# A change to a kernel

A Trainium2 kernel in raw Bass. Each change is traced through the code before it is run; then its result is given, and at the end why.

## The inputs

From the reference program:

~~~python
D_MODEL = 1024
BATCH = 1
SEQ = 256
DEPTH = 1
GRID_W = 64
CTX_LEN = 256
N_DA_HEADS = 4
DA_HEAD_DIM = 64
DA_V_DIM = 2 * DA_HEAD_DIM
QK_WIDTH = N_DA_HEADS * 2 * DA_HEAD_DIM
ATTN_WIDTH = N_DA_HEADS * DA_V_DIM
N_FOURIER_GROUPS = 4
FOURIER_GROUP_DIM = 128
FOURIER_WIDTH = N_FOURIER_GROUPS * FOURIER_GROUP_DIM
MIX_WIDTH = ATTN_WIDTH + FOURIER_WIDTH
IN_PROJ_WIDTH = 2 * QK_WIDTH + ATTN_WIDTH + FOURIER_WIDTH
ROPE_THETA = 10000.0
ROPE_AXIS_DIM = DA_HEAD_DIM // 2
Q_BLOCK = 128
N_GROUPS = 4
EXPERTS_PER_GROUP = 8
N_EXPERTS = N_GROUPS * EXPERTS_PER_GROUP
TOP_K = 2
D_EXPERT = 512
MOE_BLOCK = 128
N_MOD = 6
EPS = 1e-6
DEPTH_2 = 2
N_MIXERS = 4
D_FF = 2816
REL_BUCKETS = 32
REL_MAX_DIST = 2048
REL_HEADS = 8
A_HEADS = 8
A_HEAD_DIM = D_MODEL // A_HEADS
IDX_HEADS = 8
IDX_DIM = 64
TOPK_MAX = 256
A_SPLITS = (D_MODEL, 2 * D_MODEL, 3 * D_MODEL,
            3 * D_MODEL + IDX_HEADS * IDX_DIM,
            3 * D_MODEL + IDX_HEADS * IDX_DIM + IDX_DIM)
def setup_inputs(seed=0):
    out = dict(first_inputs(seed))
    for name, value in second_inputs(seed + 1).items():
        if name != "x":
            out[name + "_2"] = value
    return out
def setup_inputs(seed=0):
    import zlib
    import numpy as np
    out = dict(_drawn_inputs(seed))
    spreads = {}
    factors = {'g_mix_norm': 2.755,
     'lambda_q1': 3.524,
     'lambda_k1': 5.768,
     'g_subln': 3.322,
     'b_router_group': 5.204,
     'b_router_expert': 5.559,
     'b_b_in_2': 3.993,
     'b_ln_g_2': 3.439,
     'b_ln_b_2': 8.0,
     'g_ffn_norm': 3.057,
     'b_b_sp_2': 3.297}
    for name, (base, spread) in spreads.items():
        noise = np.random.default_rng([zlib.crc32(name.encode()), seed]).standard_normal(out[name].shape)
        drawn = base * np.exp(spread * noise) if base else spread * noise
        out[name] = __import__('jax').numpy.asarray(drawn.astype(out[name].dtype))
    for name, factor in factors.items():
        out[name] = (out[name] * factor).astype(out[name].dtype)
    return out
~~~

## The kernel

This version passes the check below. Parts that the changes do not touch are left out, as marked.

~~~python
import math
from contextlib import ExitStack
import numpy as np
import concourse.bass as bass
from concourse import mybir
ALU = mybir.AluOpType
ACT = mybir.ActivationFunctionType
F32 = mybir.dt.float32
F32R = mybir.dt.float32r
AX_X = mybir.AxisListType.X
P = 128
D = 1024
KT = D // P
T = 256
# ... lines 15 to 17 left out
UW = 256
# ... lines 19 to 21 left out
HEADS1, HD1 = 4, 64
NE, DE = 32, 512
SLOTS = 64
NP = NE // 2
EX_RING = 12
EX_UNIT = 2048
TAKES = SLOTS
FF = 2816
FFC = FF // UW
HEADS2 = 8
TOPK = 64
BH = 3072
BT = BH // P
BGROUPS = 8
LAMBDA_INIT = 0.8 - 0.6 * math.exp(-0.3 * 0)
FAR = -1.0e38
TAKEN = -3.0e38
ADA_GROUPS = 4
CONSTS = {}
_at = 0
# ... lines 42 to 48 stand in the diff
FIRST = CONSTS["ones"][1]
U_ADA1 = 0
U_IN = U_ADA1 + 8
U_ADA2 = U_IN + 8
U_OUT = U_ADA2 + 16
U_MOE = U_OUT + 4
U_F = [U_MOE]
U_A = U_F[0] + 3 * FFC
U_AOUT = U_A + 15
U_F.append(U_AOUT + 4)
U_F.append(U_F[1] + 3 * FFC)
U_B = U_F[2] + 3 * FFC
U_BOUT = U_B + 24
U_F.append(U_BOUT + 12)
C_F = [i * FFC for i in range(4)]
C_H = [0, FFC, 2 * FFC, 3 * FFC + 12]
C_HB = 3 * FFC
LOOP = 4
N_UNITS = U_F[3] + 3 * FFC
def gate_unit(u0, ch):
# ... lines 69 to 77 left out
def constants():
    c = np.zeros((P, NCONST), np.float64)
    def put(name, a):
        lo, _ = CONSTS[name]
        c[:a.shape[0], lo:lo + a.shape[1]] = a
    p = np.arange(P)
    put("ident", np.eye(P))
    put("ones", np.ones((P, P)))
    put("flip", np.eye(P)[::-1])
    rot = np.zeros((P, P))
# ... lines 88 to 92 left out
    put("rot", rot)
    tok = np.arange(T)
    inv = (np.float32(10000.0) ** (-np.arange(0, 32, 2, dtype=np.float32) / np.float32(32))).astype(np.float32)
    pos = np.stack([tok // 64, tok % 64]).astype(np.float32)
    ang = (pos[(p % 64) // 32] * inv[(p % 32) % 16][:, None]).astype(np.float32)
    put("cos", np.cos(ang.astype(np.float64)))
    put("sin", np.sin(ang.astype(np.float64)))
    n = np.outer(tok, tok) % T
    cn, sn = np.cos(2 * np.pi * n / T), np.sin(2 * np.pi * n / T)
    for t in range(TT):
        lo = CONSTS["dft_cos"][0] + t * T
        c[:, lo:lo + T] = cn[t * P:(t + 1) * P]
        lo = CONSTS["dft_sin"][0] + t * T
        c[:, lo:lo + T] = sn[t * P:(t + 1) * P]
    m = np.outer(p, p) % P
    put("dft_ccos", np.cos(2 * np.pi * m / P) / math.sqrt(T * P))
    put("dft_csin", -np.sin(2 * np.pi * m / P) / math.sqrt(T * P))
    for t in range(TT):
        lo = CONSTS["causal"][0] + t * T
        c[:, lo:lo + T] = np.where(tok[None, :] <= (t * P + p)[:, None], 0.0, FAR)
    dist = np.maximum(T - 1 - np.arange(512), 0)
    large = 16 + (np.log(np.maximum(dist, 1).astype(np.float32) / np.float32(16)) / np.float32(math.log(2048 / 16))
                  * np.float32(16)).astype(np.int32)
    bucket = np.where(dist < 16, dist, np.minimum(large, 31))
    put("buckets", (np.arange(32)[:, None] == bucket[None, :]).astype(np.float64))
    sel = np.zeros((P, 8))
    for g in range(ADA_GROUPS):
        sel[32 * g, 2 * g] = sel[32 * g + 1, 2 * g + 1] = 1.0
    put("sel", sel)
# ... lines 122 to 127 stand in the diff
          w_router_expert, b_router_expert, w_gate, w_up, w_down, g_final, norm_g_2, final_g_2,
          ffn_w_in_2, ffn_w_out_2, rel_table_2, a_w_in_2, a_w_out_2, b_w_in_2, b_b_in_2, b_ln_g_2,
          b_ln_b_2, b_w_sp_2, b_b_sp_2, b_w_out_2, consts, out):
    stack = ExitStack()
    with stack:
        def sb(name, shape, dt=F32):
            return stack.enter_context(nc.sbuf_tensor(name, shape, dt))
        def sem(name):
            return stack.enter_context(nc.semaphore(name))
        ring = sb("ring", [P, RING, KT * UW])
        xT = sb("xT", [P, KT, T])
        scr = sb("scr", [P, KT * T])
        hT = scr[:, :].rearrange("p (k t) -> p k t", k=KT)
        split_at = nc.sbuf_base
        w_hi, w_lo = sb("w_hi", [P, SPLIT, KT * UW], F32R), sb("w_lo", [P, SPLIT, KT * UW], F32R)
        h_at = nc.sbuf_base
        h_hi, h_lo = sb("h_hi", [P, KT, T], F32R), sb("h_lo", [P, KT, T], F32R)
        hid_at = nc.sbuf_base
        hid_hi, hid_lo = sb("hid_hi", [P, 2, 2, T], F32R), sb("hid_lo", [P, 2, 2, T], F32R)
        gated_at = nc.sbuf_base
        gated = sb("gated", [P, 6 * 512])
# ... lines 149 to 154 stand in the diff
        acc = stack.enter_context(nc.psum_tensor("acc", [P, KT, T], F32))
        wk = stack.enter_context(nc.psum_tensor("wk", [P, 4, 512], F32))
        accf = acc[:, :, :].rearrange("p k t -> p (k t)")
        def const(name):
            lo, hi = CONSTS[name]
            return con[:, lo:hi]
        sel = const("sel")
        ident, ones, rot, flip = const("ident"), const("ones"), const("rot"), const("flip")
        cosT, sinT = const("cos"), const("sin")
        dft_cos = const("dft_cos").rearrange("p (t n) -> p t n", t=TT)
        dft_sin = const("dft_sin").rearrange("p (t n) -> p t n", t=TT)
        dft_ccos, dft_csin = const("dft_ccos"), const("dft_csin")
        causal = const("causal").rearrange("p (t n) -> p t n", t=TT)
        buckets = const("buckets")
        groups = const("groups")
        before, slots = const("before"), const("slots")
        used = [0]
        def area(n, at=None):
            if at is None:
# ... lines 174 to 176 left out
            return arena[:, at:at + n]
# ... lines 178 to 211 left out
        std = sb("std", [P, T + TT])
# ... lines 213 to 230 left out
        sq_ready, ss_ready, std_ready = sem("sq_ready"), sem("ss_ready"), sem("std_ready")
# ... lines 232 to 241 left out
        sc_ps, max_ready, exp_ready, attn_ready = (sem("sc_ps"), sem("max_ready"), sem("exp_ready"),
                                                   sem("attn_ready"))
        at_ps, at_ready, pv_ps, pv_ready = sem("at_ps"), sem("at_ready"), sem("pv_ps"), sem("pv_ready")
        sub_sq, sub_ss, sub_std, sub_done = sem("sub_sq"), sem("sub_ss"), sem("sub_std"), sem("sub_done")
        resid_ready, bank_whole = sem("resid_ready"), sem("bank_whole")
        rt_ps, rt_sb, rt_max, rt_exp, rt_g = sem("rt_ps"), sem("rt_sb"), sem("rt_max"), sem("rt_exp"), sem("rt_g")
        gt_ps, gt_sb, gt_out, gates_in = sem("gt_ps"), sem("gt_sb"), sem("gt_out"), sem("gates_in")
        silu_ready, hidden_ready, tail_in = sem("silu_ready"), sem("hidden_ready"), sem("tail_in")
        h2_ps, h2_ready, rank_ps, rank_ready = sem("h2_ps"), sem("h2_ready"), sem("rank_ps"), sem("rank_ready")
        ex_in = [sem(f"ex_in{j}") for j in range(EX_RING)]
        ex_done, pick_ready = sem("ex_done"), sem("pick_ready")
        xg_ps, xg_ready = sem("xg_ps"), sem("xg_ready")
        ex_silu, ex_hidden, turned_ps, turned_ready = (sem("ex_silu"), sem("ex_hidden"), sem("turned_ps"),
                                                       sem("turned_ready"))
        y0_ps, y_ready = sem("y0_ps"), sem("y_ready")
        spread_ps, spread_ready, spread_done = sem("spread_ps"), sem("spread_ready"), sem("spread_done")
        fb_in, fb_up, fb_silu, fb_mul, fb_hidden, fb_down = (sem("fb_in"), sem("fb_up"), sem("fb_silu"),
                                                             sem("fb_mul"), sem("fb_hidden"), sem("fb_down"))
        bias_in = sem("bias_in")
        rel_used, mask_ready = sem("rel_used"), sem("mask_ready")
# ... lines 262 to 267 stand in the diff
        ln_mean, ln_var, ln_std, ln_ready = sem("ln_mean"), sem("ln_var"), sem("ln_std"), sem("ln_ready")
        first_closed = sem("first_closed")
        sp_ps, sp_done = sem("sp_ps"), sem("sp_done")
        fin_ps, fin_sb, out_done = sem("fin_ps"), sem("fin_sb"), sem("out_done")
        reldist_dram = nc.dram_tensor("reldist_dram", (HEADS2, 512), F32, kind="Internal").ap()
        gates_dram = nc.dram_tensor("gates_dram", (NE, T), F32, kind="Internal").ap()
        base1 = area(8192)
        x_rows, c_rows = base1[:, 0:2048], base1[:, 2048:4096]
        cT = base1[:, 4096:6144].rearrange("p (k t) -> p k t", k=KT)
        hcT = base1[:, 6144:8192].rearrange("p (k t) -> p k t", k=KT)
        x_rows = x_rows.rearrange("p (a d) -> p a d", a=TT)
        c_rows = c_rows.rearrange("p (a d) -> p a d", a=TT)
        prob = base1[:, 0:2048].rearrange("p (b m k) -> p b m k", b=2, m=2)
        attn = base1[:, 2048:3072].rearrange("p (b k) -> p b k", b=2)
        attnT = base1[:, 3072:5120].rearrange("p (b k t) -> p b k t", b=2, k=4)
        heads_o = base1[:, 5120:6144].rearrange("p (h t) -> p h t", h=4)
        dft_sb = base1[:, 6144:8192].rearrange("p (g a n) -> p g a n", g=4, a=2)
        mixT = area(2048).rearrange("p (k t) -> p k t", k=KT)
        raw = mixT
        qT = area(1024).rearrange("p (k t) -> p k t", k=4)
# ... lines 288 to 294 left out
        gates = arena[:, 0:NE * T].rearrange("p (e t) -> p e t", e=NE)
        lg = arena[:, 8192:8264].rearrange("p (t n) -> p t n", t=2)
        rt = arena[:, 8264:8264 + 512]
        gT = arena[:, 8800:9056]
        fb_w = arena[:, 11648:17792].rearrange("p (w n) -> p w n", w=3)
# ... lines 300 to 311 left out
        def ex_slot(j):
# ... lines 313 to 317 left out
            return arena[:, at:at + EX_UNIT]
# ... lines 319 to 324 left out
        flag = stack.enter_context(nc.sbuf_tensor("flag", [P, 1], mybir.dt.int32))
        used[0] = 0
        qA = area(2048).rearrange("p (k t) -> p k t", k=8)
        kA = area(2048).rearrange("p (k t) -> p k t", k=8)
        vA = area(2048).rearrange("p (k f) -> p k f", k=2)
        qiA = area(1024).rearrange("p (k t) -> p k t", k=4)
        kiA = area(256)
        wiA = area(16).rearrange("p (t h) -> p t h", t=2)
        bias = area(3072).rearrange("p (h j) -> p h j", h=8)
        score = area(512).rearrange("p (t k) -> p t k", t=2)
        amask = area(512).rearrange("p (t k) -> p t k", t=2)
        relb = area(1024).rearrange("p (b k) -> p b k", b=2)
        lgA = area(1024).rearrange("p (b t k) -> p b t k", b=2, t=2)
        prA = area(1024).rearrange("p (b t k) -> p b t k", b=2, t=2)
        ptA = area(1024).rearrange("p (b k t) -> p b k t", b=2, k=2)
        mixA = area(2048).rearrange("p (k t) -> p k t", k=8)
        top8 = area(16).rearrange("p (t k) -> p t k", t=2)
        stA = area(64)
        used[0] = 0
        uB = area(6144).rearrange("p (k t) -> p k t", k=BT)
        vB = area(6144).rearrange("p (t f) -> p t f", t=2)
        wspT = area(1024).rearrange("p (g t) -> p g t", g=8)
# ... lines 347 to 353 stand in the diff
        sil = gated[:, 0:1024].rearrange("p (b m t) -> p b m t", b=2, m=2)
        hid = gated[:, 1024:2048].rearrange("p (b m t) -> p b m t", b=2, m=2)
        spb = scr[:, 0:512].rearrange("p (j t k) -> p j t k", j=2, t=2)
        ropea = scr[:, 0:1024].rearrange("p (b k t) -> p b k t", b=2, k=2)
        ropeb = scr[:, 1024:2048].rearrange("p (b k t) -> p b k t", b=2, k=2)
        stdh, rstdh = gated[:, 0:1024], gated[:, 1024:2048]
        nmax, nbias, sums, rsum = (sm(16).rearrange("p (s m) -> p s m", m=2) for _ in range(4))
        reltab = sb("reltab", [32, HEADS2])
        reldist = gated[0:HEADS2, 0:512]
        rstd_ctx, std_ctx = gated[:, 1024:1024 + T], gated[:, 1280:1280 + T]
        mod_rows = gated[:, 2048:2560]
        rows2d = lambda v: v.rearrange("(r q) -> r q", q=P)
        ROWS = [(rows1[0:48, :], rows2d(b_ada[0])), (rows1[48:56, :], rows2d(g_mix_norm[0])),
                (rows1[56:64, :], rows2d(g_ffn_norm[0])), (rows1[64:72, :], rows2d(g_final)),
                (rows1[72:120, :], norm_g_2.rearrange("l n (r q) -> (l n r) q", q=P)),
                (rows1[120:128, :], rows2d(final_g_2)),
                (rows2[0:24, :], rows2d(b_b_in_2[0, 0:BH])), (rows2[24:48, :], rows2d(b_ln_g_2[0])),
                (rows2[48:72, :], rows2d(b_ln_b_2[0])), (rows2[72:73, :], g_subln),
                (rows3[0:1, :], lambda_q1), (rows3[1:2, :], lambda_q2),
# ... lines 373 to 382 left out
        ada_v = w_ada[0].rearrange("(k p) (b f) -> b k p f", p=P, f=KT * UW)
        in_v = w_in[0].rearrange("(k p) (u f) -> u p k f", p=P, f=UW)
        out_v = w_out[0].rearrange("(k p) (u f) -> u p k f", p=P, f=UW)
        gate_v = w_gate[0].rearrange("e (k p) (u f) -> u e p k f", p=P, f=UW)
        up_v = w_up[0].rearrange("e (k p) (u f) -> u e p k f", p=P, f=UW)
# ... lines 388 to 391 left out
        ffin_v = [ffn_w_in_2[i // 2, i % 2].rearrange("(k p) (u f) -> u p k f", p=P, f=UW) for i in range(4)]
        ffout_v = [ffn_w_out_2[i // 2, i % 2].rearrange("(u k p) f -> u p k f", p=P, k=2) for i in range(4)]
        aout_v = a_w_out_2[0].rearrange("(k p) (u f) -> u p k f", p=P, f=UW)
        ain_v = a_w_in_2[0].rearrange("(k p) f -> p k f", p=P)
        bin_v = b_w_in_2[0].rearrange("(k p) (u f) -> u p k f", p=P, f=UW)
        bout_v = b_w_out_2[0].rearrange("(u k p) f -> u p k f", p=P, k=2)
        A_UNITS = [3072, 3328, 3584] + [UW * u for u in range(12)]
        def slot_cols(u, w=UW):
# ... lines 400 to 402 left out
        fin = arena[:, 0:2048]
        sq2 = arena[:, 0:2048]
        std3, rstd3 = arena[:, 2048:2048 + T], arena[:, 2560:2560 + T]
        mix_hi = nc.alloc_sbuf_tensor_at("mix_hi", [P, KT, T], F32R, offset=gated_at)
        mix_lo = nc.alloc_sbuf_tensor_at("mix_lo", [P, KT, T], F32R, offset=hid_at)
        u_scaled_sb = nc.alloc_sbuf_tensor_at("u_scaled_sb", [P, 2, 2, T], F32, offset=hid_at)
        def halves(hi, v, w=UW, rows=False):
# ... lines 410 to 415 left out
        def split_high(v, i=None):
            if v >= split_of(N_UNITS):
                return
            u, n = unit_of(v), KT * (136 if v == TAIL else UW)
# ... lines 420 to 425 left out
            nc.scalar.activation(w_hi[:, v % SPLIT, 0:n], ring[:, u % RING, 0:n], ACT.Copy).then_inc(w_hi_ready, 1)
        def split_low(v, i=None, eng=nc.vector):
            if v >= split_of(N_UNITS):
                return
            u, n = unit_of(v), KT * (136 if v == TAIL else UW)
# ... lines 431 to 435 left out
        block = stack.enter_context(nc.Block())
# ... lines 437 to 447 left out
        def _(sp):
# ... lines 449 to 528 left out
            for a, lo in enumerate(A_UNITS):
# ... lines 530 to 535 left out
                else:
                    fetch(u, slot_cols(u), ain_v[:, :, lo:lo + UW])
# ... lines 538 to 554 left out
        def _(pe):
# ... lines 556 to 592 left out
            def first_rows3(dst, v, fresh):
                wh, wl = halves(w_hi, v), halves(w_lo, v)
                for t in range(TT):
                    r = slice(t * P, (t + 1) * P)
                    for k in range(KT):
                        if t == 0:
                            pe.wait_ge(h_hi_ready, fresh + k + 1)
                        mm(dst[:, t * UW:(t + 1) * UW], h_hi[:, k, r], wh[:, k, :], start=t == 0 and k == 0, stop=False,
                           skip_group_check=True)
                        mm(dst[:, t * UW:(t + 1) * UW], h_hi[:, k, r], wl[:, k, :], start=False, stop=False,
                           skip_group_check=True)
                for t in range(TT):
                    r = slice(t * P, (t + 1) * P)
                    for k in range(KT):
                        if t == 0:
                            pe.wait_ge(h_lo_ready, fresh + k + 1)
                        last = mm(dst[:, t * UW:(t + 1) * UW], h_lo[:, k, r], wh[:, k, :], start=False, stop=False,
                                  skip_group_check=True)
                return last
            def project_rows3(dst, v, close_row=None, closes=True):
                wh, wl = halves(w_hi, v), halves(w_lo, v)
                for t in range(TT):
                    r = slice(t * P, (t + 1) * P)
                    for k in range(KT):
                        last = triple(dst[:, t * UW:(t + 1) * UW], (h_hi[:, k, r], h_lo[:, k, r]),
# ... lines 618 to 627 left out
            def project_rows(dst, w, src):
                for t in range(TT):
                    for k in range(KT):
                        last = mm(dst[:, t * UW:(t + 1) * UW], src[:, k, t * P:(t + 1) * P], w[:, k, :],
# ... lines 632 to 699 left out
            pe.wait_ge(std_ready, 1)
# ... lines 701 to 730 left out
            for r in range(4):
                pe.wait_ge(grp_out, r + 1)
                if r == 0:
                    pe.wait_ge(std_ready, 2)
# ... lines 735 to 845 left out
            mm(wk[:, 3, 0:NE], before, chosen[0], start=True, stop=True)
            mm(wk[:, 3, NE:2 * NE], ones, chosen[0], start=True, stop=False)
            mm(wk[:, 3, NE:2 * NE], before, chosen[1], start=False, stop=True)
# ... lines 849 to 873 left out
            def expert_pair(p, i):
# ... lines 875 to 881 left out
                for s in range(4):
                    both_in(s)
                    for q in range(4):
                        k = 4 * (s % 2) + q
                        for j in range(2):
                            own = slice(j * SLOTS, (j + 1) * SLOTS)
# ... lines 888 to 900 left out
                for s in range(2):
                    both_in(4 + s)
                    for half in range(2):
                        for f in range(2):
                            for j in range(2):
                                own = slice(j * SLOTS, (j + 1) * SLOTS)
# ... lines 907 to 954 left out
            def swiglu(u0, c0, ch0, n, j_norm, before_last=None):
                fresh = KT * (j_norm + 1)
                def gate_up(u, ch, i):
                    for j in range(2):
# ... lines 959 to 964 left out
                        elif ch == 1 and i is None:
                            pe.wait_ge(std_ready, j_norm + 4)
# ... lines 967 to 1019 left out
            pe.wait_ge(std_ready, 5)
# ... lines 1021 to 1063 left out
                    last = mm(o, vA[:, k, h * P:(h + 1) * P], ptA[:, h % 2, k, :], start=(k == 0), stop=(k == 1))
                last.then_inc(apv_ps, 1)
            a_scores(0)
            a_scores(1)
            for h in range(HEADS2):
                if h + 2 < HEADS2:
                    a_scores(h + 2)
                a_turn(h)
                if h >= 1:
                    a_values(h - 1)
            a_values(HEADS2 - 1)
            pe.wait_ge(mix_lo_ready, 2 + HEADS2)
            for a in range(4):
                last = project3(accf[:, a * 512:(a + 1) * 512], split(U_AOUT + a), src=(mix_hi, mix_lo))
                last.then_inc(unit_done, 1)
            feed(1, 2)
            def turn_wsp():
                pe.wait_ge(wsp_masked, 1)
                for gr in range(BGROUPS):
                    last = nc.tensor.transpose(wkf[:, 4 + gr // 2, (gr % 2) * P:(gr % 2 + 1) * P], wsp[:, gr, :], ident)
# ... lines 1084 to 1090 stand in the diff
                v = split(U_B + a)
                if a == 0:
                    pe.wait_ge(wsp_ready, 1)
                first_banks.append(b)
                if a == 0:
                    return first_rows3(b, v, 5 * KT)
                return project_rows3(b, v, closes=False)
            for a in range(3):
                n = g[0]
                pe.wait_ge(grp_out, n - 3)
                open_rows(wk[:, n % 4, :], a).then_inc(unit_done, 1)
# ... lines 1102 to 1109 stand in the diff
                last.then_inc(first_closed, 1)
            for j in range(2):
                last = mm(accf[:, j * 512:(j + 1) * 512], ones,
                          wspT[:, 4 * j:4 * j + 4, :].rearrange("p g t -> p (g t)"), start=True, stop=True)
            last.then_inc(w1_ps, 1)
            for a in range(3, 12):
                v = split(U_B + a)
                group(lambda b: project_rows3(b, v, lambda b, t: close_row(b, t, a)), ends_unit=True)
            for a in range(12, 24):
                v = split(U_B + a)
                group(lambda b: project3(b, v), ends_unit=True)
            pe.wait_ge(ln_ready, 2)
            pe.wait_ge(grp_out, g[0])
            def spatial(q):
                if q >= 4:
                    pe.wait_ge(sp_done, q - 3)
                for j in range(2):
                    f = 2 * q + j
                    for t in range(TT):
                        last = mm(wk[:, q % 4, j * T + t * P:j * T + (t + 1) * P], vB[:, t, f * P:(f + 1) * P],
# ... lines 1130 to 1149 left out
        def _(act):
            chain = [0]
            def link(ins):
                chain[0] += 1
                ins.then_inc(act_step, 1)
                act.wait_ge(act_step, chain[0])
# ... lines 1156 to 1165 left out
            A(cols[:, 0:P], accf[:, 16:16 + P], ACT.Copy).then_inc(cols_ready, 1)
            A(cols[:, P + 16:P + NR2], accf[:, 16 + P:NR2 + P], ACT.Copy).then_inc(cols_ready, 1)
            A(lam_cols[0:64, :], accf[0:64, 256:260], ACT.Copy).then_inc(cols_ready, 1)
            def mod_row(b, done, bank):
# ... lines 1170 to 1172 left out
                A(mod_rows, accf[:, bank * 512:(bank + 1) * 512], ACT.Copy).then_inc(modrow_ready, 1)
# ... lines 1174 to 1178 left out
            def root(n, ps, dst=std):
                act.wait_ge(ss_ready, n + 1)
                A(dst[:, 0:T], ps, ACT.Sqrt, bias=eps_col, scale=1.0 / D).then_inc(std_ready, 1)
# ... lines 1182 to 1192 left out
            def fold(j, gcol, before=lambda c: None):
                for c in range(4):
                    before(c)
                    act.wait_ge(resid_ready, 4 * (j + 1) + c + 1)
                    for k in (2 * c, 2 * c + 1):
                        A(h_hi[:, k, :], xT[:, k, :], ACT.Copy, scale=gcol[:, k:k + 1]).then_inc(h_hi_ready, 1)
# ... lines 1199 to 1203 left out
            def fold_root(j, bank):
# ... lines 1205 to 1208 left out
                A(std[:, 0:n], wk[:, bank, 0:n], ACT.Sqrt, bias=eps_col if j else eps2_col, scale=1.0 / D).then_inc(std_ready, 1)
# ... lines 1210 to 1215 left out
            A(w_hi[:, 0, 0:KT * UW // 2], ring[:, U_IN % RING, 0:KT * UW // 2], ACT.Copy).then_inc(first_hi, 1)
# ... lines 1217 to 1223 left out
            A(w_hi[:, 0, KT * UW // 2:], ring[:, U_IN % RING, KT * UW // 2:], ACT.Copy).then_inc(w_hi_ready, 1)
# ... lines 1225 to 1237 left out
            def take(dst, unit=None, two=False, scale=1.0):
                b = bank(unit)
                A(dst, b.rearrange("p (k t) -> p k t", k=2) if two else b, ACT.Copy, scale=scale).then_inc(grp_out, 1)
# ... lines 1241 to 1244 left out
            for c in range(4):
                last = A(cT[:, 2 * c:2 * c + 2, :].rearrange("p k t -> p (k t)"), accf[:, c * 512:(c + 1) * 512], ACT.Copy)
# ... lines 1247 to 1259 left out
            A(reldist[:, :], accf[0:HEADS2, 512:1024], ACT.Copy).then_inc(reldist_sb, 1)
# ... lines 1261 to 1265 left out
            for j in range(2):
                take(vv[:, 2:4, j * UW:(j + 1) * UW], two=True)
                take(vv[:, 0:2, j * UW:(j + 1) * UW], U_IN + 4 + j, two=True)
                if j == 0:
                    split_high(7)
            for j in range(2):
                take(ff[:, :, j * UW:(j + 1) * UW], U_IN + 6 + j, two=True)
# ... lines 1273 to 1277 left out
            for pair in range(2):
                b = bank()
                A(half(mixT[:, 4 + 2 * pair:6 + 2 * pair, :]), b, ACT.Copy)
                A(half(h_hi[:, 4 + 2 * pair:6 + 2 * pair, :]), b, ACT.Copy).then_inc(grp_out, 1)
# ... lines 1282 to 1289 left out
            def turned(s):
# ... lines 1291 to 1294 left out
                A(attnT[:, h % 2, :, t * P:(t + 1) * P],
                  accf[:, 0:512].rearrange("p (k t) -> p k t", k=4),
                  ACT.Copy).then_inc(at_ready, 1)
            def head_out(h):
                act.wait_ge(pv_ps, h + 1)
                A(heads_o[:, h, :], accf[:, 1536 + (h % 2) * T:1536 + (h % 2 + 1) * T], ACT.Copy).then_inc(pv_ready, 1)
# ... lines 1301 to 1330 left out
            A(h_hi[:, 0:4, :], mixT[:, 0:4, :], ACT.Copy).then_inc(mix_hi_ready, 1)
# ... lines 1332 to 1336 left out
            A(lg, wk[:, 1, 0:128].rearrange("p (t n) -> p t n", t=2)[:, :, 0:36], ACT.Copy).then_inc(rt_sb, 1)
            act.wait_ge(h2_ps, 1)
            A(h2[:, 0, :, :], accf[:, 0:D].rearrange("p (q k) -> p k q", k=KT), ACT.Copy).then_inc(h2_ready, 1)
# ... lines 1340 to 1346 left out
            def gathered(p, i, half):
                n = 2 * p + half + 1
                act.wait_ge(xg_ps, n if i is None else i * 4 + n)
                A(xg[:, p % 2, 4 * half:4 * half + 4, :].rearrange("p k s -> p (k s)"), wk[:, 1, :],
                  ACT.Copy).then_inc(xg_ready, 1)
            def expert_pair(p, i):
# ... lines 1353 to 1360 left out
                A(y_rows[:, 0:512], wk[:, 2, :], ACT.Copy).then_inc(y_ready, 1)
# ... lines 1362 to 1368 left out
            with act.If(act.value_load(flag[0:1, 0:1], min_val=0, max_val=1)):
                act.wait_ge(gt_ps, 1)
                A(gT[0:NE, :], wk[0:NE, 2, 0:T], ACT.Copy).then_inc(gt_sb, 1)
# ... lines 1372 to 1374 left out
                for q in range(4):
                    act.dma_start(gates[:, 8 * q:8 * q + 8, :],
                                  gates_dram[8 * q:8 * q + 8, :].rearrange("(o e) t -> o e t", o=1)
                                  .to_broadcast([P, 8, T])).then_inc(gates_in, 16)
# ... lines 1379 to 1382 left out
            def swiglu(u0, c0, n, j_norm):
# ... lines 1384 to 1391 left out
                def high(ch, i):
                    act.wait_ge(hidden_ready, c0 + ch + 1 if i is None else i * LOOP + (c0 + ch + 1))
                    A(hid_hi[:, ch % 2, :, :], hid[:, ch % 2, :, :], ACT.Copy).then_inc(hid_hi_ready, 1)
# ... lines 1395 to 1435 left out
            for a in range(4):
                b = bank(U_A + 11 + a)
                for t in range(TT):
                    last = A(vA[:, t, a * UW:(a + 1) * UW], b[:, t * UW:(t + 1) * UW], ACT.Copy,
# ... lines 1440 to 1450 left out
            def a_turned(h):
# ... lines 1452 to 1454 left out
                A(ptA[:, h % 2, :, :].rearrange("p k t -> p (k t)"), wk[:, 2 + h % 2, :], ACT.Copy).then_inc(apt_ready, 1)
            def a_out(h):
                act.wait_ge(apv_ps, h + 1)
                o = accf[:, (h % 2) * 512:(h % 2) * 512 + T]
                A(mixA[:, h, :], o, ACT.Copy)
                A(mix_hi[:, h, :], o, ACT.Copy).then_inc(apv_ready, 1)
            a_exps(0)
            for h in range(HEADS2):
                if h + 1 < HEADS2:
                    a_exps(h + 1)
                a_turned(h)
                if h >= 1:
                    a_out(h - 1)
            a_out(HEADS2 - 1)
            fold(2, norm2[:, 16:24], lambda c: c < 3 and split_high(VA + 15 + c))
            split_high(VA + 18)
            swiglu(U_F[1], C_F[1], FFC, 2)
            act.wait_ge(resid_ready, 16)
            act.dma_start(wsp, b_w_sp_2[0].rearrange("g t s -> t g s")).then_inc(wsp_in, 16)
            act.dma_start(bspb, b_b_sp_2[0].rearrange("(o g) t -> o g t", o=1).to_broadcast([P, BGROUPS, P])).then_inc(wsp_in, 16)
            fold(3, norm2[:, 24:32])
            split_high(after_feed(1))
# ... lines 1477 to 1488 stand in the diff
                if a < 3:
                    act.wait_ge(first_closed, a + 1)
                for t in range(TT):
                    last = A(vB[:, t, a * UW:(a + 1) * UW], b[:, t * UW:(t + 1) * UW], ACT.Gelu_apprx_tanh,
                             scale=rstd[:, T + t:T + t + 1], accum_out=stB[:, 12 * t + a:12 * t + a + 1])
                last.then_inc(grp_out, 1)
                if a == 1:
                    act.wait_ge(w1_ps, 1)
                    A(wsum.rearrange("p g t -> p (g t)"), accf[:, 0:1024], ACT.Copy).then_inc(w1_ready, 1)
                if a < 11:
                    split_high(VB + a + 1)
            for a in range(12):
                act.wait_ge(grp_out, 43 + 12 + a + 1)
                for m in range(2):
                    last = A(uB[:, 2 * a + m, :], u_scaled_sb[:, a % 2, m, :], ACT.Gelu_apprx_tanh,
                             bias=bu_cols[:, 2 * a + m:2 * a + m + 1])
                last.then_inc(u_ready, 1)
                split_high(VB + 12 + a)
                if a == 0:
                    act.wait_ge(ln_mean, 1)
                if a in (0, 2, 4, 6):
# ... lines 1510 to 1513 left out
                    A(sqB[:, 0:BH // 2], vB[:, t, hf * (BH // 2):(hf + 1) * (BH // 2)], ACT.Square,
                      bias=stB[:, 26 + t:27 + t], accum_out=stB[:, 28 + q:29 + q]).then_inc(ln_var, 1)
                if a == 8:
                    act.wait_ge(ln_mean, 2)
                    A(stB[:, 34:36], stB[:, 32:34], ACT.Sqrt, bias=eps_col, scale=1.0 / BH).then_inc(ln_std, 1)
            def pair_high(q):
# ... lines 1520 to 1522 left out
                A(hid_hi[:, q % 2, :, :], uB[:, 2 * q:2 * q + 2, :], ACT.Copy).then_inc(hid_hi_ready, 1)
# ... lines 1524 to 1535 left out
            A(fin[:, 0:D], accf[:, 0:D], ACT.Copy).then_inc(fin_sb, 1)
            act.wait_ge(fin_ps, 2)
            A(fin[:, D:2 * D], accf[:, D:2 * D], ACT.Copy).then_inc(fin_sb, 1)
        @block.gpsimd
        def _(pool):
            def low(dst, src, hi, ready):
                nc.gpsimd.tensor_tensor(dst, src, hi.bitcast(F32), ALU.subtract).then_inc(ready, 1)
            def hidden(ch0, n):
                def one(ch, i):
                    pool.wait_ge(hid_hi_ready, ch0 + ch + 1 if i is None else i * LOOP + (ch0 + ch + 1))
                    low(hid_lo[:, ch % 2, :, :], hid[:, ch % 2, :, :], hid_hi[:, ch % 2, :, :], hid_lo_ready)
# ... lines 1547 to 1558 left out
            for r in range(4):
# ... lines 1560 to 1565 left out
                nc.gpsimd.tensor_tensor(ropeb[:, r % 2, :, :], raw[:, 2 * r:2 * r + 2, :],
                                        cosT.rearrange("p (o t) -> p o t", o=1).to_broadcast([P, 2, T]),
                                        ALU.mult).then_inc(rope_cos, 1)
            pool.wait_ge(grp_out, 20)
            low(h_lo[:, 4:8, :], mixT[:, 4:8, :], h_hi[:, 4:8, :], mix_lo_ready)
# ... lines 1571 to 1573 left out
            for h in range(HEADS2):
                pool.wait_ge(apv_ready, h + 1)
                low(mix_lo[:, h, :], mixA[:, h, :], mix_hi[:, h, :], mix_lo_ready)
# ... lines 1577 to 1581 left out
            for q in range(BT // 2):
                pool.wait_ge(hid_hi_ready, C_HB + q + 1)
                low(hid_lo[:, q % 2, :, :], uB[:, 2 * q:2 * q + 2, :], hid_hi[:, q % 2, :, :], hid_lo_ready)
            hidden(C_H[3], FFC)
        @block.vector
        def _(dve):
            chain = [0]
            def link(ins):
                chain[0] += 1
                ins.then_inc(dve_step, 1)
                dve.wait_ge(dve_step, chain[0])
# ... lines 1593 to 1602 left out
            dve.wait_ge(std_ready, 1)
            link(V.reciprocal(rstd[:, 0:T], std[:, 0:T]))
            V.tensor_tensor(hT, xT[:, :, :], rstd[:, 0:T].rearrange("p (o t) -> p o t", o=1).to_broadcast([P, KT, T]),
                            ALU.mult).then_inc(x_scaled, 1)
            def modulation(lo, hi):
                for j in range(2):
                    for b in range(lo // 16, hi // 16):
                        at = 1024 + 32 * b
                        last = V.tensor_tensor(
                            mod[:, 16 * b:16 * b + 16, j].rearrange("p (g c) -> p c g", g=4),
                            accf[:, at:at + 32].rearrange("p (c g j) -> p c g j", c=4, g=4)[:, :, :, j],
                            ada_b[:, 16 * b:16 * b + 16].rearrange("p (g c) -> p c g", g=4), ALU.add)
# ... lines 1615 to 1617 left out
            for j in range(2):
                last = V.scalar_tensor_tensor(a_mix[:, j, :], mod[:, 8:16, j], 1.0, g_mix, ALU.add, ALU.mult)
            last.then_inc(mod_ready, 1)
            dve.wait_ge(mod_ready, 1)
            def norm(n, src, dst, gcol):
                dve.wait_ge(std_ready, n + 1)
                link(V.reciprocal(rstd[:, 0:T], std[:, 0:T]))
# ... lines 1625 to 1627 left out
            half = KT * UW // 2
            def shifted(k):
                return V.tensor_scalar(hcT[:, k, :], hT[:, k, :], a_mix[:, 0, k:k + 1], mod[:, k, 0:1], ALU.mult, ALU.add)
# ... lines 1631 to 1651 left out
            dve.wait_ge(std_ready, 2)
# ... lines 1653 to 1659 left out
            link(V.tensor_scalar(neg_lam, neg_lam, -LAMBDA_INIT, None, ALU.add))
            for v in range(SPLIT + 1, 8):
                split_low(v)
            for r in range(4):
# ... lines 1664 to 1666 left out
                link(V.tensor_tensor(tmp, accf[:, r * 512:(r + 1) * 512].rearrange("p (k t) -> p k t", k=2),
                                     sinT.rearrange("p (o t) -> p o t", o=1).to_broadcast([P, 2, T]), ALU.mult))
                dst = qT[:, 2 * r:2 * r + 2, :] if r < 2 else kT[:, 2 * r - 4:2 * r - 2, CTX:CTX + T]
                V.tensor_tensor(dst, tmp, ropeb[:, r % 2, :, :], ALU.add).then_inc(rope_done, 1)
            def maxima(s):
                dve.wait_ge(sc_ps, s + 1)
                link(V.tensor_reduce(out=nmax[:, s, :], in_=wk[:, 2 * (s % 2):2 * (s % 2) + 2, :], op=ALU.max, axis=AX_X))
                V.tensor_scalar(nbias[:, s, :], nmax[:, s, :], -(HD1 ** -0.5), None, ALU.mult).then_inc(max_ready, 1)
            def combine(s):
# ... lines 1676 to 1681 left out
                V.scalar_tensor_tensor(attn[:, s % 2, :], prob[:, s % 2, 0, :], rsum[:, s, 0:1], prob[:, s % 2, 1, :],
                                       ALU.mult, ALU.add).then_inc(attn_ready, 1)
# ... lines 1684 to 1691 left out
            V.scalar_tensor_tensor(a_ffn, mod[:, 32:40, 0], 1.0, g_ffn, ALU.add, ALU.mult).then_inc(mod_ready, 1)
# ... lines 1693 to 1705 left out
            for a in range(4):
                dve.wait_ge(unit_done, U_OUT + a + 1)
                for m in (2 * a, 2 * a + 1):
                    last = V.scalar_tensor_tensor(xT[:, m, :], acc[:, m, :], mod[:, 16 + m, 0:1], xT[:, m, :],
                                                  ALU.mult, ALU.add)
# ... lines 1711 to 1716 left out
            for t in range(TT):
# ... lines 1718 to 1724 left out
                link(V.tensor_reduce(out=gmax, in_=lg[:, t, 0:4], op=ALU.max, axis=AX_X))
                V.tensor_scalar(gneg, gmax, -1.0, None, ALU.mult)
                link(V.scalar_tensor_tensor(pick, lg[:, t, 0:4], gmax, groups[:, 0:4], ALU.is_equal, ALU.mult))
                link(V.tensor_reduce(out=first, in_=pick, op=ALU.min, axis=AX_X))
                link(V.tensor_scalar(pick, groups[:, 0:4], first, None, ALU.is_equal))
                link(V.tensor_scalar(off, pick, 1.0e30, -1.0e30, ALU.mult, ALU.add))
                V.memset(rt[:, e0 + 32:e0 + 40], -2.0e30)
                for gr in range(4):
                    last = V.tensor_scalar(rt[:, e0 + 8 * gr:e0 + 8 * gr + 8], lg[:, t, 4 + 8 * gr:12 + 8 * gr],
                                           pick[:, gr:gr + 1], off[:, gr:gr + 1], ALU.mult, ALU.add)
# ... lines 1735 to 1742 left out
            for t in range(TT):
# ... lines 1744 to 1749 left out
                link(V.scalar_tensor_tensor(e2, e2, 1.0, gsum, ALU.add, ALU.mult))
# ... lines 1751 to 1756 left out
            for t in range(TT):
                last = V.scalar_tensor_tensor(rank[:, t, :], wk[:, 3, NE * t:NE * (t + 1)], 1.0, rt[:, 80 * t:80 * t + NE],
                                              ALU.add, ALU.mult)
            link(last)
            link(V.tensor_scalar(rank, rank, -1.0, None, ALU.add))
            V.scalar_tensor_tensor(over, rank, float(TAKES), rt[:, 256:320].rearrange("p (t e) -> p t e", t=TT),
                                   ALU.is_ge, ALU.mult)
            link(V.tensor_reduce(out=most, in_=wk[:, 3, 64:64 + NE], op=ALU.max, axis=AX_X))
            V.tensor_scalar(flag[:, :], most, float(TAKES), None, ALU.is_gt).then_inc(rank_ready, 1)
            def choose(p, i):
                for j in range(2):
                    e = 2 * p + j if i is None else i * 4 + (2 * p + j)
                    for t in range(TT):
                        V.tensor_scalar(pick_at[:, t, j * SLOTS:(j + 1) * SLOTS], slots, r_rank[:, e, t:t + 1], None,
# ... lines 1771 to 1773 left out
            def turned_pick(p, i):
                dve.wait_ge(spread_ps, p + 1 if i is None else i * 2 + (p + 1))
                V.tensor_copy(spread[:, p % 2, :], wk[:, 0, 0:T])
                for j in range(2):
                    own = slice(j * SLOTS, (j + 1) * SLOTS)
# ... lines 1779 to 1822 left out
            def added(dst, sq):
                link(V.tensor_tensor(sq[:, 0:4 * T], sq[:, 0:4 * T], sq[:, 4 * T:8 * T], ALU.add))
                link(V.tensor_tensor(sq[:, 0:2 * T], sq[:, 0:2 * T], sq[:, 2 * T:4 * T], ALU.add))
                return V.tensor_tensor(dst, sq[:, 0:T], sq[:, T:2 * T], ALU.add)
            def fold(j, gcol, resid, next_split=None):
# ... lines 1828 to 1839 left out
                if j == 0:
                    dve.wait_ge(y_done, 4)
                    link(added(sq_sum[:, 0:T], sq2))
                    last = V.scalar_tensor_tensor(sq_sum[:, 0:T], sq_sum[:, T:2 * T], EPS, sq_sum[:, 0:T], ALU.mult,
                                                  ALU.add)
                last.then_inc(sum_ready, 1)
            def fold_root(j):
                dve.wait_ge(std_ready, j + 4)
                n = T + TT if j in (1, 4) else T
                V.reciprocal(rstd[:, 0:n], std[:, 0:n]).then_inc(rstd_ready, 1)
                dve.wait_ge(rstd_ready, j + 1)
            def by_rstd():
                return rstd[:, 0:T].rearrange("p (o t) -> p o t", o=1).to_broadcast([P, 2, T])
# ... lines 1853 to 1895 left out
            def moe_resid(c):
                for m in (2 * c, 2 * c + 1):
                    last = V.scalar_tensor_tensor(xT[:, m, :], acc[:, m, :], mod[:, 40 + m, 0:1], xT[:, m, :],
                                                  ALU.mult, ALU.add)
# ... lines 1900 to 1912 left out
            def ffn_resid(n, c):
                m = slice(2 * c, 2 * c + 2)
                whole(n if n < 3 else 4, c, U_F[n] + 3 * FFC)
                V.scalar_tensor_tensor(xT[:, m, :], acc[:, m, :], 0.5, xT[:, m, :], ALU.mult, ALU.add).then_inc(resid_ready, 1)
# ... lines 1917 to 1946 left out
            for t in range(TT):
                for pair in range(2):
                    for odd in range(2):
                        dve.wait_ge(grp_out, g0 + 5 + r)
                        for j in range(2):
                            h = 4 * pair + 2 * j + odd
                            ins = V.scalar_tensor_tensor(score[:, t, :], relb[:, r % 2, j * T:(j + 1) * T],
                                                         wiA[:, t, h:h + 1], score[:, t, :], ALU.mult, ALU.add)
# ... lines 1955 to 1959 left out
            link(V.tensor_tensor(score, score, causal, ALU.add))
# ... lines 1961 to 1978 left out
            def a_maxima(h):
# ... lines 1980 to 1982 left out
                link(V.tensor_tensor(lgA[:, h % 2, :, :], wk[:, h % 2, :].rearrange("p (t k) -> p t k", t=2), amask,
                                     ALU.add))
                link(V.tensor_reduce(out=stA[:, 32 + 2 * h:34 + 2 * h], in_=lgA[:, h % 2, :, :], op=ALU.max, axis=AX_X))
# ... lines 1986 to 1995 left out
            for h in range(HEADS2):
                if h + 1 < HEADS2:
                    a_maxima(h + 1)
                a_normal(h)
            def a_resid(a):
                dve.wait_ge(unit_done, U_AOUT + a + 1)
                V.tensor_tensor(xT[:, 2 * a:2 * a + 2, :], acc[:, 2 * a:2 * a + 2, :],
                                xT[:, 2 * a:2 * a + 2, :], ALU.add).then_inc(resid_ready, 1)
                if a < 2:
                    split_low(VA + 15 + a)
            fold(2, norm2[:, 16:24], a_resid, VA + 17)
            split_low(VA + 18)
            swiglu(U_F[1], C_F[1], C_H[1], FFC, 2)
            fold(3, norm2[:, 24:32], lambda c: ffn_resid(1, c), after_feed(1) - 1)
            split_low(after_feed(1))
            swiglu(U_F[2], C_F[2], C_H[2], FFC, 3)
            fold(4, norm2[:, 32:40], lambda c: ffn_resid(2, c), after_feed(2) - 1)
            split_low(after_feed(2))
            fold_root(4)
# ... lines 2015 to 2020 stand in the diff
                    if 2 + f * 10 // BT != a:
                        continue
                    V.scalar_tensor_tensor(affB[:, f, :], wsum[:, f // 3, :], lnb_cols[:, f:f + 1], bspb[:, f // 3, :],
                                           ALU.mult, ALU.add)
            dve.wait_ge(grp_out, 43 + 12)
            link(V.tensor_reduce(out=stB[:, 24:26], in_=stB[:, 0:24].rearrange("p (t a) -> p t a", t=2),
                                 op=ALU.add, axis=AX_X))
            V.tensor_scalar(stB[:, 26:28], stB[:, 24:26], -1.0 / BH, None, ALU.mult).then_inc(ln_mean, 1)
            def scaled_u(a):
                dve.wait_ge(unit_done, U_B + 12 + a + 1)
                if a >= 2:
                    dve.wait_ge(u_ready, a - 1)
                V.tensor_tensor(u_scaled_sb[:, a % 2, :, :], wk[:, (43 + 12 + a) % 4, :].rearrange("p (m t) -> p m t", m=2),
                                by_rstd(), ALU.mult).then_inc(grp_out, 1)
            for a in range(12, 19):
                scaled_u(a - 12)
                split_low(VB + a)
            dve.wait_ge(ln_var, 4)
            V.tensor_reduce(out=stB[:, 32:34], in_=stB[:, 28:32].rearrange("p (t a) -> p t a", t=2),
                            op=ALU.add, axis=AX_X).then_inc(ln_mean, 1)
# ... lines 2041 to 2045 left out
            for t in range(TT):
                V.tensor_scalar(vB[:, t, :], vB[:, t, :], stB[:, 26 + t:27 + t], stB[:, 36 + t:37 + t],
                                ALU.add, ALU.mult).then_inc(ln_ready, 1)
# ... lines 2049 to 2053 left out
            def spatial(q):
                dve.wait_ge(sp_ps, q + 1)
                for j in range(2):
                    f = 2 * q + j
                    y = spb[:, j, :, :]
                    last = V.scalar_tensor_tensor(
                        y, wk[:, q % 4, j * T:(j + 1) * T].rearrange("p (t k) -> p t k", t=2), lng_cols[:, f:f + 1],
                        affB[:, f, :].rearrange("p (o t) -> p o t", o=1).to_broadcast([P, 2, P]), ALU.mult, ALU.add)
# ... lines 2062 to 2072 left out
            def b_resid(c):
                m = slice(2 * c, 2 * c + 2)
                whole(3, c, U_BOUT + 12)
                V.tensor_tensor(xT[:, m, :], acc[:, m, :], xT[:, m, :], ALU.add).then_inc(resid_ready, 1)
# ... lines 2077 to 2083 left out
_INS = ["x", "c", "ctx", "c_ctx", "w_ada", "b_ada", "g_mix_norm", "g_ffn_norm", "w_in", "lambda_q1", "lambda_k1",
        "lambda_q2", "lambda_k2", "g_subln", "w_fourier", "w_out", "w_router_group", "b_router_group",
        "w_router_expert", "b_router_expert", "w_gate", "w_up", "w_down", "g_final", "norm_g_2", "final_g_2",
        "ffn_w_in_2", "ffn_w_out_2", "rel_table_2", "a_w_in_2", "a_w_out_2", "b_w_in_2", "b_b_in_2", "b_ln_g_2",
# ... lines 2088 to 2107 left out
~~~

## The check

Each version is built for the chip and then run in the instruction-level simulator with its race detector on. The run must end, and the outputs must be finite and agree with the reference within bounds. A version can fail by a data race, a semaphore race, a deadlock, NaN or inf, wrong values, a read of memory that it has not written, or a refusal by the build. The simulator fills memory that was never written with NaN and refuses most reads of bytes that still belong to an earlier tile. The race detector takes semaphore waits and drains, with what follows from them, as order. Queue order serves between TensorE's matmuls and transposes, except in the row-tile case below; on another engine it does not order a compute instruction's write after an earlier compute instruction's read, whatever the distance. It also counts as data races, when nothing orders them, two engines on one PSUM bank and 32-partition quadrant, reads included; two matmuls from different row tiles of one tiling mode into one bank and quadrant; and two Pool instructions in which different Q7 cores both read or both write the same 16 partitions, the cores being counted from each operand's start partition. A wait on an engine's compute instruction covers its earlier compute instructions. Most reads of SBUF or PSUM bytes last written under another tensor's name are refused, padding included.

## Change 1, to the kernel above

~~~diff
--- before.py
+++ after.py
@@ -42,7 +42,7 @@
 for _name, _w in (("ident", P), ("sel", 8), ("ones", P), ("buckets", 512), ("rot", P), ("flip", P), ("cos", T), ("sin", T),
                   ("dft_cos", TT * T), ("dft_sin", TT * T), ("dft_ccos", P), ("dft_csin", P),
                   ("causal", TT * T), ("groups", 8),
-                  ("before", P), ("slots", SLOTS)):
+                  ("before", P), ("slots", SLOTS), ("parts", 4)):
     CONSTS[_name] = (_at, _at + _w)
     _at += _w
 NCONST = _at
@@ -122,6 +122,8 @@
     put("groups", np.tile(np.arange(8)[None, :] - 99.0, (P, 1)))
     put("before", np.triu(np.ones((P, P)), 1))
     put("slots", np.tile(np.where(np.arange(SLOTS) < TAKES, np.arange(SLOTS), -7)[None, :], (P, 1)))
+    low = np.array([[0, 1, 0, 1], [0, 0, 1, 1]]).T
+    put("parts", np.stack([low[:, 0], 1 - 2 * low[:, 0], low[:, 1], 1 - 2 * low[:, 1]], axis=1))
     return c.astype(np.float32)
 def build(nc, x, c, ctx, c_ctx, w_ada, b_ada, g_mix_norm, g_ffn_norm, w_in, lambda_q1, lambda_k1,
           lambda_q2, lambda_k2, g_subln, w_fourier, w_out, w_router_group, b_router_group,
@@ -149,6 +151,7 @@
         con = sb("con", [P, NCONST])
         cols = sb("cols", [P, 2 * P])
         small = sb("small", [P, 352])
+        arena_at = nc.sbuf_base
         arena = sb("arena", [P, 18432])
         ex_ring = nc.alloc_sbuf_tensor_at("ex_ring", [P, 2 * SPLIT, EX_UNIT], F32, offset=split_at)
         h2 = nc.alloc_sbuf_tensor_at("h2", [P, TT, KT, P], F32, offset=h_at)
@@ -262,6 +265,7 @@
         a_ps, a_max, a_exp, a_norm = sem("a_ps"), sem("a_max"), sem("a_exp"), sem("a_norm")
         apt_ps, apt_ready, apv_ps, apv_ready = (sem("apt_ps"), sem("apt_ready"), sem("apv_ps"),
                                                 sem("apv_ready"))
+        std_high, bin_high, bin_ready = sem("std_high"), sem("bin_high"), sem("bin_ready")
         wsp_in, wsp_masked, wsp_ps, wsp_ready = (sem("wsp_in"), sem("wsp_masked"), sem("wsp_ps"),
                                                  sem("wsp_ready"))
         w1_ps, w1_ready, binrow_in = sem("w1_ps"), sem("w1_ready"), sem("binrow_in")
@@ -347,7 +351,13 @@
         bspb = area(1024).rearrange("p (g t) -> p g t", g=8)
         wsum = area(1024).rearrange("p (g t) -> p g t", g=8)
         wsp = area(1024).rearrange("p (g t) -> p g t", g=8)
-        binrow = arena[0:1, 15360:15360 + BH]
+        binrow = arena[0:4, 15360:15360 + BH]
+        spb4 = arena[0:4, 6144:6144 + BH]
+        bin4 = nc.alloc_sbuf_tensor_at("bin4", [4, BH], F32R, offset=arena_at)[:, :]
+        binh = nc.alloc_sbuf_tensor_at("binh", [4, BH], F32R, offset=arena_at + 4 * 9216)[:, :]
+        std4 = nc.alloc_sbuf_tensor_at("std4", [4, T], F32R, offset=arena_at + 4 * BH)[:, :]
+        stdh4 = nc.alloc_sbuf_tensor_at("stdh4", [4, T], F32R, offset=arena_at + 4 * (BH + T))[:, :]
+        parts = const("parts")[0:4, :]
         stB = sm(64)
         affB = gated[:, 0:BT * P].rearrange("p (k t) -> p k t", k=BT)
         sqB = scr
@@ -1084,7 +1094,7 @@
                 last.then_inc(wsp_ps, 1)
             feed(2, 3, turn_wsp)
             def close_row(b, t, a):
-                return mm(b[:, t * UW:(t + 1) * UW], std[0:1, t * P:(t + 1) * P], binrow[0:1, a * UW:(a + 1) * UW],
+                return mm(b[:, t * UW:(t + 1) * UW], std4[:, t * P:(t + 1) * P], bin4[:, a * UW:(a + 1) * UW],
                           start=False, stop=True, skip_group_check=True)
             first_banks = []
             def open_rows(b, a):
@@ -1102,8 +1112,7 @@
                 if a == 1:
                     totals(4, (n + 2) % 4)
                 g[0] += 1
-            pe.wait_ge(std_ready, 8)
-            pe.wait_ge(binrow_in, 16)
+            pe.wait_ge(bin_ready, 1)
             for a in range(3):
                 for t in range(TT):
                     last = close_row(first_banks[a], t, a)
@@ -1477,12 +1486,15 @@
             swiglu(U_F[2], C_F[2], FFC, 3)
             act.wait_ge(wsp_ps, 1)
             A(wspT.rearrange("p g t -> p (g t)"), wk[:, 2:4, :].rearrange("p b n -> p (b n)"), ACT.Copy).then_inc(wsp_ready, 1)
-            act.dma_start(binrow, b_b_in_2[:, BH:2 * BH]).then_inc(binrow_in, 16)
+            act.dma_start(binrow, b_b_in_2[:, BH:2 * BH].to_broadcast([4, BH])).then_inc(binrow_in, 16)
             fold(4, norm2[:, 32:40])
             split_high(after_feed(2))
             VB = split_of(U_B) + SPLIT
             fold_root(4, 2)
             split_high(VB)
+            A(stdh4, std[0:4, 0:T], ACT.Copy).then_inc(std_high, 1)
+            act.wait_ge(binrow_in, 16)
+            A(binh, binrow, ACT.Copy).then_inc(bin_high, 1)
             act.wait_ge(rstd_ready, 5)
             for a in range(12):
                 b = bank(U_B + a)
@@ -2015,6 +2027,13 @@
             VB = split_of(U_B) + SPLIT
             for a in range(12):
                 split_low(VB + a)
+                if a == 0:
+                    dve.wait_ge(std_high, 1)
+                    link(V.tensor_scalar(spb4[:, 0:T], stdh4.bitcast(F32), parts[:, 1:2], None, ALU.mult))
+                    V.scalar_tensor_tensor(std4, std[0:4, 0:T], parts[:, 0:1], spb4[:, 0:T], ALU.mult, ALU.add)
+                    dve.wait_ge(bin_high, 1)
+                    link(V.tensor_scalar(spb4, binh.bitcast(F32), parts[:, 3:4], None, ALU.mult))
+                    V.scalar_tensor_tensor(bin4, binrow, parts[:, 2:3], spb4, ALU.mult, ALU.add).then_inc(bin_ready, 1)
                 if a == 2:
                     dve.wait_ge(w1_ready, 1)
                 for f in range(BT):
~~~

### Trace

1. The diff, in order.
 - CONSTS gains "parts", 4 columns at the end; `con` grows by 16 bytes per partition.
 - `constants()` fills parts rows 0-3 from `low`.
 - `arena_at` records `nc.sbuf_base` before `arena`.
 - New semaphores are `std_high`, `bin_high` and `bin_ready`.
 - `binrow` becomes 4 partitions; `spb4` (arena 6144:9216) is new, as are `bin4`, `binh`, `std4`, `stdh4` laid over the arena.
 - `close_row` uses `std4` and `bin4`, K=4.
 - PE waits `bin_ready` 1 in place of `std_ready` 8 and `binrow_in` 16.
 - ACT broadcasts the row DMA and adds two copies, into `stdh4` and `binh`.
 - DVE adds four instructions at a == 0.

2. Arithmetic of the parts. `low` transposed has rows (0,0),(1,0),(0,1),(1,1). Row 0 of std4 is 0·std + 1·stdh = high; row 1 is 1·std − stdh = low; rows 2 and 3 repeat these. For bin4 rows 0 and 1 are binh, and rows 2 and 3 are binrow − binh. The K=4 sum is hi·hi + lo·hi + hi·lo + lo·lo, which is the old product. Values are as intended.

3. Does `arena_at` equal the arena's start once `con` has grown? The old width is 3536 floats = 14144 bytes, a multiple of 32; the new one is 3540 floats = 14160, not such a multiple. `cols` is 1024 bytes and `small` 1408, both multiples of 32. If allocation rounds, the rounding falls beside `con`, and the base before `arena` is already aligned; if nothing rounds, the two agree as well. The overlays land as written.

4. Overlay extents. bin4 is arena columns 0-3071, std4 3072-3327, stdh4 3328-3583, spb4 6144-9215, binh 9216-12287, binrow 15360-18431, which ends exactly at 18432. uB is 0-6143 and vB is 6144-12287, so spb4 lies on vB t=0 and binh on vB t=1. binrow lies over wsp (15360-16383) and above; ACT waits `wsp_ps` 1 before its DMA, so the transposes that read wsp are done.

5. Does a vB write catch binh or spb4 still in use? ACT writes vB at a=0 after `first_closed` 1; PE increments that after `bin_ready` 1, which comes from DVE's last new instruction. That instruction reads spb4, and binh's reader is linked before it. Closed by `pe.wait_ge(bin_ready, 1)`. For uB over bin4, ACT's first uB write waits `grp_out` 56, raised by `scaled_u(0)` after `unit_done` for U_B + 12, later than every close_row. Closed too.

6. sq2 is arena 0:2048 and DVE's fold(0) reads it in `added`. The bin4 write follows `fold_root(4)`, whose `dve.wait_ge(std_ready, 8)` depends on the total made from fold(4)'s later sums. That orders it.

7. Names. bin4 is written and read as bin4, std4 as std4, and binh and stdh4 are read through `bitcast`, which only changes the dtype, as `low` does with `hi.bitcast(F32)`. spb4 and binrow are arena on both sides. No new read is of another tensor's bytes. The matmul has both operands in F32R from partition 0, K=4, 128 stationary columns and 256 moving, output within one bank; nothing illegal shows.

8. Deadlock question. ACT raises `std_high` after split_high(VB) and `bin_high` after the DMA, neither behind the new DVE work. DVE reaches them after split_low(VB), then gives `bin_ready`; PE has opened its three banks by then. `rstd_ready` 5 comes from fold_root(4), ahead of the loop. No cycle is visible.

9. ACT neighbours. `fold_root(4, 2)` writes `std[:, 0:n]` and increments `std_ready`. Then split_high(VB) runs, and then `A(stdh4, std[0:4, 0:T], ACT.Copy)` reads std on the same engine. Is there a printed ACT wait between them covering the write? `rstd_ready` 5 would, but it stands after the new copies. split_high's waits are in lines left out; by its role they concern the ring and the split slot. The Trainium skill's ScalarE/VectorE notes measured a read directly after a same-engine write as stale without a semaphore (VectorE page, the DRAIN warning). This access looks unordered, with the hidden lines as the only doubt.

10. DVE neighbours, at a = 0:
 - I1: `link(V.tensor_scalar(spb4[:, 0:T], stdh4...))` writes spb4 columns 0-255 and is waited for.
 - I2: `V.scalar_tensor_tensor(std4, std[0:4, 0:T], parts[:, 0:1], spb4[:, 0:T], ...)` reads spb4 columns 0-255; it has no link and no increment.
 - `dve.wait_ge(bin_high, 1)`.
 - I3: `link(V.tensor_scalar(spb4, binh...))` writes spb4 columns 0-3071, including 0-255.
 - I4: bin4 from spb4, incrementing `bin_ready`.
 Is I3's write ordered after I2's read? I2 raises no semaphore. The wait between them is for ACT's binh copy, which follows only `binrow_in` 16, from ACT's own DMA, and ACT waits on nothing from I2. The link's wait after I3 comes too late. The check states that on an engine other than TensorE queue order does not order a write after an earlier read. Partitions 0-3, arena columns 6144-6399 are thus read by I2 and overwritten by I3 with nothing ordering the two.

11. Does std4 reach PE in order? I4's `bin_ready` is on a later DVE compute instruction than I2, and a wait on an engine's compute instruction covers its earlier compute instructions; I3's link covers it as well. That side closes.

12. Weighing. The spb4 write-after-read on DVE is certain on every schedule and stands wholly in printed lines. The std read-after-write on ACT is likely and of the same kind, and comes slightly earlier. Values, names and progress hold. The forecast is a data race.

Verdict before the run: it fails with a data race (chance of passing: 6 in 100).

### Result

The version failed with a data race.

~~~text
RaceCondition: Single-core race (core 0)
READ(std) without proper synchronization with prior op WRITE(std) which is Activation instruction #533, but this READ is only synchronized with Activation instructions through #531.
Prior Instruction I-11664 : ACT Activation wait:S[ss_ready]>=8 out=[dt.float32@std_set:[[258, 128], [1, 258]]] in=[dt.float32@wk_set+1024:[[2048, 128], [1, 258]], dt.float32@small_set+120:[[352, 128], [1, 1]], 0.0009765625, 0] func=ActivationFunctionType.Sqrt  update:S[std_ready]++1
Current Instruction I-11668 : ACT Activation out=[dt.float32r@stdh4_54_set:[[256, 4], [1, 256]]] in=[dt.float32@std_set:[[258, 4], [1, 256]], 0, 1, 0] func=ActivationFunctionType.Copy  update:S[std_high]++1
~~~

## Trying a fix

Step 9 found it: Activation #533 (I-11664) writes `std`, and I-11668 reads it for `stdh4`, covered only through #531. The copy needs `std_ready` 8, the count `fold_root(4)` waits for on DVE. Step 10's unlinked `spb4` reader is mended too.

~~~diff
--- before.py
+++ after.py
@@ -1493,4 +1493,5 @@
             fold_root(4, 2)
             split_high(VB)
+            act.wait_ge(std_ready, 8)
             A(stdh4, std[0:4, 0:T], ACT.Copy).then_inc(std_high, 1)
             act.wait_ge(binrow_in, 16)
@@ -2031,5 +2032,5 @@
                     dve.wait_ge(std_high, 1)
                     link(V.tensor_scalar(spb4[:, 0:T], stdh4.bitcast(F32), parts[:, 1:2], None, ALU.mult))
-                    V.scalar_tensor_tensor(std4, std[0:4, 0:T], parts[:, 0:1], spb4[:, 0:T], ALU.mult, ALU.add)
+                    link(V.scalar_tensor_tensor(std4, std[0:4, 0:T], parts[:, 0:1], spb4[:, 0:T], ALU.mult, ALU.add))
                     dve.wait_ge(bin_high, 1)
                     link(V.tensor_scalar(spb4, binh.bitcast(F32), parts[:, 3:4], None, ALU.mult))
~~~

The eighth `std_ready` comes from the Sqrt itself, already issued on ACT, so the wait orders the copy and cannot block. The `link` makes the second `spb4` write follow its reader, and its counter keeps `dve_step` in step. No new space or semaphore is used. What remains is a hidden user of the arena columns under the overlays or an F32R rounding surprise; passing is likely. Chance of passing: 87 in 100.

The patched version passed the check.

The pass confirms that the reported race on `std` is gone and that no fault is left which the check finds; the patched version was not run on a chip. The wait cures the reported fault. No run tested the `link` hunk alone, so the need for it rests on the code. The added wait on ACT can hold the queue until the Sqrt has finished, so "cannot block" above holds only in the sense that it cannot deadlock. Moving `act.wait_ge(rstd_ready, 5)` above the copy would also order it.

## Why change 1 failed

The deciding rule comes from the check: waits, drains and what follows from them are order, and among the compute instructions of one engine queue order serves only between TensorE's matmuls and transposes, except in the row-tile case. The VectorE page of the Trainium skill warns that the pipeline flush after each Vector instruction, which is not an explicit drain, does not make a same-engine read-after-write safe.

Before the change ACT did not read this `std` back at this place. PE read it after `pe.wait_ge(std_ready, 8)`, and DVE after its wait in `fold_root(4)`.

Harm on a chip is unclear. The page measured stale reads between consecutive instructions and says one intervening DVE op removed them. Here the `w_hi` copy in `split_high(VB)` comes between, and no run shown here was on a chip.

The trace in hindsight. Step 9 reached the reported pair. Step 12 ranked it second, behind the DVE pair of step 10, which no run showed. DVE's first new instruction waits for `std_high`, which the faulty ACT read itself raises, so the ACT pair had to come first.

Step 9 rested on the left-out waits of `split_high`; the result settles that they do not cover the write.

Step 10's read and later write of `spb4[:, 0:T]` hold against the code. The patched version lacks this fault, since the reader of `spb4[:, 0:T]` is now linked before the second write. Its pass does not show whether the check would have reported that pair.

To carry over. When an added instruction reads a buffer written earlier on the same queue of an engine other than TensorE, look for a wait or a drain before it that covers that write, whatever the distance. A wait standing just after the new line does not help.
